# A change to a kernel

A Trainium2 kernel in Tile. Each change is traced through the code before it is run; then its result is given, and at the end why.

## The inputs

From the reference program:

~~~python
D_MODEL = 1024
BATCH = 1
SEQ = 1024
DEPTH = 1
DEC_BATCH = 8
DEC_SEQ = 8
PAST_LEN = 4096
PAGE_SIZE = 128
N_HEADS = 8
N_KV_HEADS = 2
HEAD_DIM = 64
GQA_GROUP = N_HEADS // N_KV_HEADS
WINDOW = 128
ATTN_WIDTH = N_HEADS * HEAD_DIM
KV_WIDTH = N_KV_HEADS * HEAD_DIM
SCALE = HEAD_DIM ** -0.5
HG_HEADS = 4
HG_DK = 128
HG_DV = 128
HG_KEY_WIDTH = HG_HEADS * HG_DK
HG_WIDTH = HG_HEADS * HG_DV
HG_CHUNK = 64
MIX_WIDTH = ATTN_WIDTH + HG_WIDTH
IN_SPLITS = [ATTN_WIDTH, KV_WIDTH, KV_WIDTH, HG_KEY_WIDTH, HG_KEY_WIDTH, HG_WIDTH, HG_WIDTH]
IN_WIDTH = sum(IN_SPLITS)
D_FF = 2816
EPS = 1e-6
kernel_name = "hymba_swa_sink_hgrn2_macaron_step"
_drawn_inputs = setup_inputs
def setup_inputs(seed: int = 0) -> dict:
    key = jax.random.key(seed)
    ks = jax.random.split(key, 24)
    f32 = jnp.float32
    win_buf = min(WINDOW, PAST_LEN)
    def nrm(k, shape, scale):
        return jax.random.normal(k, shape, f32) * scale
    def gain(k, shape):
        return 1.0 + 0.02 * jax.random.normal(k, shape, f32)
    return {
        "x_prompt": nrm(ks[0], (BATCH, SEQ, D_MODEL), 1.0),
        "x_sample": nrm(ks[1], (DEC_BATCH, DEC_SEQ, D_MODEL), 1.0),
        "cache_k_win": nrm(ks[2], (DEPTH, DEC_BATCH, win_buf, N_KV_HEADS, HEAD_DIM), 1.0),
        "cache_v_win": nrm(ks[3], (DEPTH, DEC_BATCH, win_buf, N_KV_HEADS, HEAD_DIM), 1.0),
        "state_hgrn": nrm(ks[4], (DEPTH, DEC_BATCH, HG_HEADS, HG_DK, HG_DV), 0.5),
        "w_in": nrm(ks[5], (DEPTH, D_MODEL, IN_WIDTH), D_MODEL ** -0.5),
        "b_in": nrm(ks[6], (DEPTH, IN_WIDTH), 0.02),
        "attn_sinks": nrm(ks[7], (DEPTH, N_HEADS), 0.5),
        "attn_out_norm": gain(ks[8], (DEPTH, ATTN_WIDTH)),
        "hg_lb_logits": nrm(ks[9], (DEPTH + 1, HG_KEY_WIDTH), 0.1),
        "hg_out_norm": gain(ks[10], (DEPTH, HG_DV)),
        "w_out": nrm(ks[11], (DEPTH, MIX_WIDTH, D_MODEL), MIX_WIDTH ** -0.5),
        "ffn1_w_gu": nrm(ks[12], (DEPTH, D_MODEL, 2 * D_FF), D_MODEL ** -0.5),
        "ffn1_w_down": nrm(ks[13], (DEPTH, D_FF, D_MODEL), D_FF ** -0.5),
        "ffn2_w_gu": nrm(ks[14], (DEPTH, D_MODEL, 2 * D_FF), D_MODEL ** -0.5),
        "ffn2_w_down": nrm(ks[15], (DEPTH, D_FF, D_MODEL), D_FF ** -0.5),
        "norm_ffn1_pre": gain(ks[16], (DEPTH, D_MODEL)),
        "norm_ffn1_post": gain(ks[17], (DEPTH, D_MODEL)),
        "norm_mix_pre": gain(ks[18], (DEPTH, D_MODEL)),
        "norm_mix_post": gain(ks[19], (DEPTH, D_MODEL)),
        "norm_ffn2_pre": gain(ks[20], (DEPTH, D_MODEL)),
        "norm_ffn2_post": gain(ks[21], (DEPTH, D_MODEL)),
    }
def setup_inputs(seed=0):
    import zlib
    import numpy as np
    out = dict(_drawn_inputs(seed))
    spreads = {}
    factors = {'attn_sinks': 8.0,
     'attn_out_norm': 18.904,
     'hg_out_norm': 26.673,
     'norm_ffn1_pre': 3.224,
     'norm_ffn1_post': 4.64,
     'norm_mix_post': 11.33,
     'norm_ffn2_pre': 20.51,
     'norm_ffn2_post': 34.126}
    for name, (base, spread) in spreads.items():
        noise = np.random.default_rng([zlib.crc32(name.encode()), seed]).standard_normal(out[name].shape)
        drawn = base * np.exp(spread * noise) if base else spread * noise
        out[name] = __import__('jax').numpy.asarray(drawn.astype(out[name].dtype))
    for name, factor in factors.items():
        out[name] = (out[name] * factor).astype(out[name].dtype)
    return out
~~~

## The kernel

This version passes the check below. Parts that the changes do not touch are left out, as marked.

~~~python
from contextlib import ExitStack, nullcontext
import concourse.bass as bass
import concourse.tile as tile
from concourse import mybir
from concourse._compat import with_exitstack
from concourse.masks import make_identity
F32 = mybir.dt.float32
F32R = mybir.dt.float32r
I32 = mybir.dt.int32
U8 = mybir.dt.uint8
BF16 = mybir.dt.bfloat16
AF = mybir.ActivationFunctionType
# ... lines 13 to 15 left out
P = 128
D = 1024
# ... lines 18 to 34 left out
NRAW = 3
# ... lines 36 to 40 left out
def tile_step(ctx: ExitStack, tc: tile.TileContext, A: dict, O: list):
    nc = tc.nc
    V, S, G, PE = nc.vector, nc.scalar, nc.gpsimd, nc.tensor
    cp = ctx.enter_context(tc.tile_pool(name="cp", bufs=1))
    pp = ctx.enter_context(tc.tile_pool(name="pp", bufs=1))
    ps = ctx.enter_context(tc.tile_pool(name="ps", bufs=1, space=PSUM))
    dr = ctx.enter_context(tc.tile_pool(name="dr", bufs=1, space=DRAM))
    cnt = [0]
    def uid(s):
        cnt[0] += 1
        return f"{s}_{cnt[0]}"
    def mmbank(s="mm"):
        return ps.tile([P, 512], F32, tag="mm", bufs=4, name=uid(s))
    def axbank(s="ax"):
        return ps.tile([P, 512], F32, tag="ax", bufs=4, name=uid(s))
    def hslot(n):
        w = WIDTH[n]
        return pp.tile([P, 4, w], F32R, tag=f"h{w}", bufs=8 if w == 384 else 4, name=uid("h"))
    def big(dt=F32, shape=(P, 4, 384)):
        return pp.tile(list(shape), dt, tag="big", bufs=12, name=uid("big"))
    class Ahead:
        def __init__(self, loads, n=2):
            self.loads, self.ready, self.n = list(loads), [], n
        def fill(self, n=None):
            while self.loads and len(self.ready) < (self.n if n is None else n):
                self.ready.append(self.loads.pop(0)())
# ... lines 67 to 71 left out
    def rawslot(shape=(P, KC, P)):
        return pp.tile(list(shape), F32, tag="raw", bufs=NRAW, name=uid("raw"))
# ... lines 74 to 76 left out
    def tick():
        for name in list(streams):
# ... lines 79 to 85 left out
    def need(name):
        st = streams.pop(name, None)
        if st is not None:
            for _ in st[0]:
# ... lines 90 to 117 left out
    def mix_consts():
# ... lines 119 to 123 left out
        G.affine_select(band, band, pattern=[[1, 256]], compare_op=ALU.is_ge, fill=NEG,
                        base=0, channel_multiplier=-1)
        G.affine_select(band, band, pattern=[[-1, 256]], compare_op=ALU.is_ge, fill=NEG,
# ... lines 127 to 131 left out
        tmp = pp.tile([P, 8, P], I32, tag="big", bufs=12, name="mtmp")
        tf = pp.tile([P, 8, P], F32, tag="big", bufs=12, name="mtmpf")
        col, row, x = tmp[:, 0], tmp[:, 1], tmp[:, 2]
        G.iota(col, pattern=[[1, P]], base=0, channel_multiplier=0)
        G.iota(row, pattern=[[0, P]], base=0, channel_multiplier=1)
# ... lines 137 to 143 left out
        for i, h in enumerate(LEVELS[2:]):
# ... lines 145 to 152 left out
        tm2 = pp.tile([P, 4, 136], I32, tag="big", bufs=12, name="mtmp2")
        tf2 = pp.tile([P, 4, 136], F32, tag="big", bufs=12, name="mtmpf2")
        G.iota(tm2[:, 0], pattern=[[1, 136]], base=0, channel_multiplier=0)
        V.tensor_copy(tf2[:, 0], tm2[:, 0])
        G.iota(tm2[:, 1, 0:1], pattern=[[0, 1]], base=0, channel_multiplier=1)
# ... lines 158 to 174 left out
    def rsqrt(y, x, wk):
        t, q = wk
        def square():
            if y.shape[-1] == 1:
# ... lines 179 to 188 left out
    def root(y, x):
        G.tensor_tensor(y, x, mhalf[:y.shape[0], :y.shape[-1]], op=ALU.pow)
    def small():
        return pp.tile([P, 4, 8], F32, tag="small", bufs=10, name=uid("sm"))
    made = {}
    def split(hi, lo, src, lo_eng=None):
        made['S'] = S.copy(hi, src).ins
        (lo_eng or V).tensor_tensor(lo, src, hi.bitcast(F32), op=ALU.subtract)
    def load_w(src, pool, tag, bufs, shape=(P, KC, P)):
        raw = rawslot(shape)
        nc.sync.dma_start(raw, src)
        hi = pool.tile(list(shape), F32R, tag=tag, bufs=bufs, name=uid(tag + "h"))
        lo = pool.tile(list(shape), F32R, tag=tag, bufs=bufs, name=uid(tag + "l"))
        split(hi, lo, raw)
# ... lines 203 to 205 left out
    def load_up(w, c0):
        return load_w(wsrc(w, c0), pp, "wsp", 8)
    def mm3(out, a, b, first, last, resume=False):
        PE.matmul(out, a[0], b[0], start=first, stop=False, skip_group_check=resume)
        PE.matmul(out, a[0], b[1], start=False, stop=False, skip_group_check=resume)
        return PE.matmul(out, a[1], b[0], start=False, stop=last, skip_group_check=resume).ins
# ... lines 212 to 216 left out
    def proj_tok(banks, wt, h, n, ks):
        for i, bank in enumerate(banks):
            r = rows_of(n, i)
            for k2, k in enumerate(ks):
# ... lines 221 to 227 left out
    def tmp2(name, shape=(P, 512)):
        return pp.tile(list(shape), F32, tag="t2", bufs=8, name=uid(name))
    def mean_root(ss, dst=None):
        w = ss.shape[-1]
# ... lines 232 to 234 left out
        made = PE.matmul(x, omean, ss, start=True, stop=True)
# ... lines 236 to 238 left out
        V.tensor_tensor(t, x, t, op=ALU.mult)
        V.scalar_tensor_tensor(y, t, -3.0 * RS ** 2, y, op0=ALU.add, op1=ALU.mult)
        S.activation(t, y, AF.Square)
        V.tensor_tensor(t, x, t, op=ALU.mult)
# ... lines 243 to 250 left out
    def bcast_steps(part, w, out, add=None):
        ss = tmp2("ss")
        for d in range(KC):
# ... lines 254 to 258 left out
            sum_squares(G if add else V, ss[:, :w], sq[:, :w], d)
# ... lines 260 to 268 left out
        out.append(rb)
        yield
    def post_t(y, xsrc, gpost, xdst=None):
# ... lines 272 to 276 left out
        for d in range(KC):
# ... lines 278 to 281 left out
            G.tensor_tensor(part(d), part(d), xt[:, :w], op=ALU.add)
# ... lines 283 to 287 left out
    def pre_t(y, gpre, h):
# ... lines 289 to 294 left out
        for d in range(KC):
# ... lines 296 to 299 left out
            split(hi, lo, t[:, :w], G)
# ... lines 301 to 333 left out
    def post_n(n, y, sm, xsrc, xdst=None):
        def load(i):
            t = [tmp2("xt") for _ in range(2)]
# ... lines 337 to 352 left out
    def pre_n(n, y, gpre, h, dst):
# ... lines 354 to 371 left out
        for d in range(KC):
            bank = axbank("tr")
            for i in range(3):
                r = rows_of(n, i)
                PE.transpose(bank[:, i * P:i * P + r], y[d // 4][:r, i, (d % 4) * P:(d % 4) * P + P],
# ... lines 377 to 388 left out
        V.tensor_tensor(lo, src, hi.bitcast(F32), op=ALU.subtract)
# ... lines 390 to 404 left out
    def pre_s(n, y, gpre, part, SF, dst=None):
# ... lines 406 to 417 left out
        for kh in range(2):
            a = big()
            part[n].append(a)
            for k in range(4):
                bank = axbank("tr")
                for i in range(3):
                    PE.transpose(bank[:, i * P:(i + 1) * P], y[kh][:, i, k * P:(k + 1) * P], ident)
# ... lines 425 to 437 left out
        V.tensor_tensor(s1, a21, a22, op=ALU.add)
        yield
        V.tensor_tensor(s2, s1, a11, op=ALU.subtract)
        yield from factor(SF, 6, s2)
        V.tensor_tensor(a21, a11, a21, op=ALU.subtract)
        yield from factor(SF, 5, s1)
        V.tensor_tensor(a12, a12, s2, op=ALU.subtract)
# ... lines 445 to 453 left out
        for hf in range(2):
# ... lines 455 to 458 left out
    def load_first(ws):
        w = WIDTH[0]
        x = [big(F32, (P, 4, w)), big(F32, (P, 4, w))]
        raws = [big(F32, (P, KC, P)) for _ in ws]
# ... lines 463 to 480 left out
    def pre_first(x, gpre, h, raws, wts):
        w = WIDTH[0]
        spare = axbank()
        for _ in range(WARM):
            warm = PE.matmul(spare[:, :P], ones, ones, start=True, stop=True).ins
        tiles = [None] * len(raws)
        h[0] = new_h(0)
        last = {"PE": warm}
# ... lines 489 to 495 left out
        def weight(n, k, m, e="V"):
            if k == 0:
                tiles[n] = [pp.tile([P, KC, P], F32R, tag="wsp", bufs=8, name=uid("w")) for _ in range(2)]
# ... lines 499 to 502 left out
            with after(e):
                order(e, (V if e == "V" else G).tensor_tensor(lo[:, ks], raw[:, ks], hi[:, ks].bitcast(F32),
# ... lines 505 to 511 left out
                order("V", V.scalar_tensor_tensor(lo, x_part(d), g, hi.bitcast(F32), op0=ALU.mult, op1=ALU.subtract))
        def products(bank, n, ks):
            for k in ks:
                with after("PE"):
                    last["PE"] = mm3(bank[:, :w], (tiles[n][0][:, k, :], tiles[n][1][:, k, :]), hcol(h[0], k, w),
# ... lines 517 to 527 left out
        for k in (0, 4):
# ... lines 529 to 533 left out
            weight(1, k, 4, "G" if k else "V")
# ... lines 535 to 550 left out
        with after("PE"), after("V"), after("S"):
            made = mean_root(ss, rb)
        order("PE", made[0])
# ... lines 554 to 566 left out
    def make_ffn(wgu, wdn, h, tag):
# ... lines 568 to 616 left out
        def factor(u, m):
# ... lines 618 to 626 left out
            if m == 6:
                comb("t1", b12, b11)
                src = comb("t2", b22, sm_["t1"])
            elif m == 7:
                src = comb("t3", b22, b12)
            elif m == 4:
                src = comb("t4", b21, sm_["t2"])
            else:
                src = {1: b11, 2: b21, 3: b22, 5: sm_.get("t1"), 8: b12}[m]
            if m in (1, 2, 3, 8):
                w = pp.tile([P, 2, 512], F32R, tag="wsp", bufs=8, name=uid("w"))
            else:
                w = f.pool.tile([P, 2, 512], F32R, tag="wf", bufs=4, name=uid("w"))
            split(w[:, 0], w[:, 1], src)
# ... lines 641 to 687 left out
        def right_load(u):
            k = f.units[u - 1][0]
            t1, t2_ = [big(F32, (P, 3, 512)) for _ in range(2)]
# ... lines 691 to 705 left out
        def in_place(m, k, t):
            if m in halves:
                hi = pp.tile([P, 512], F32R, tag="t2", bufs=8, name=uid("fh"))
                split(hi, t.bitcast(F32R), t)
# ... lines 710 to 725 left out
        def begin(units):
# ... lines 727 to 735 left out
            for i, (kind, u, m) in enumerate(st):
                if kind == "p" and m in (1, 2, 6, 5, 7):
                    f.todo.append((i, u, m))
# ... lines 739 to 742 left out
        def prepare(i):
            while f.todo and f.todo[0][0] <= i + AHEAD:
                _, u, m = f.todo.pop(0)
                factor(u, m)
        def up(hooks={}):
            for i, (kind, u, m) in enumerate(f.steps):
# ... lines 749 to 767 left out
        def begin_down():
            W[0] = Ahead([lambda k=k, hf=hf: load_w(wdn[k * 256:(k + 1) * 256, hf * 512:hf * 512 + 512].rearrange(
                "(k p) m -> p k m", p=P), pp, "wsp", 8, (P, 2, 512)) for hf in range(2) for k in range(NK)])
            def act(k):
                t = kept_tile(k).rearrange("p (k l) w -> p k l w", k=2)[:, :, :, :WIDTH[0]]
                raw = f.pool.tile([P, 2, WIDTH[0]], F32, tag="wf", bufs=4, name=uid("ar"))
                nc.sync.dma_start(raw, acts[:, 2 * k:2 * k + 2])
                split(t[:, :, 1], t[:, :, 0], raw)
# ... lines 776 to 779 left out
        def down(last=None):
# ... lines 781 to 785 left out
            for hf in range(2):
                banks = [mmbank() for _ in range(4)]
                for kp in range(NK):
                    wt = W[0].next()
                    if hf == 0:
                        kept.append(AC[0].next())
# ... lines 792 to 794 left out
                    for i, bank in enumerate(banks):
# ... lines 796 to 806 left out
        def begin_pair(ms, inner):
            def weight(m, ks):
                n, k0 = len(ks), ks[0]
                if m in halves:
                    hi, lo = [pp.tile([P, 2, 512], F32R, tag="wsp", bufs=8, name=uid("w")) for _ in range(2)]
# ... lines 812 to 821 left out
                hi, lo = [pp.tile([P, 2, 512], F32R, tag="wsp", bufs=8, name=uid("w")) for _ in range(2)]
                split(hi[:, :n], lo[:, :n], raw[:, :n])
                return hi, lo
            def act(m, ks):
                n, k0 = len(ks), ks[0]
                t = hslot(1).rearrange("p (k l) w -> p k l w", k=2)
                if inner:
                    raw = f.pool.tile([P, 2, 384], F32, tag="wf", bufs=4, name=uid("ar"))
                else:
                    raw = pp.tile([P, 2, 384], F32, tag="h384", bufs=8, name=uid("ar"))
                nc.sync.dma_start(raw[:, :n], FA[:, k0:k0 + n, SLOT[m]])
                split(t[:, :n, 1], t[:, :n, 0], raw[:, :n])
# ... lines 834 to 838 left out
        def put(m, i, bank):
# ... lines 840 to 844 left out
            elif m == 6:
                V.tensor_tensor(y1[1][:, i], bank, y1[0][:, i], op=ALU.add)
                G.tensor_copy(y2[0][:, i], y1[1][:, i])
# ... lines 848 to 854 left out
            elif m == 7:
                add(y2[0])
                G.tensor_tensor(y2[1][:, i], y2[1][:, i], y2[0][:, i], op=ALU.add)
            else:
                add(y2[0])
        def pair(ms, inner=True, each=None, last=None, late=1):
            if ms not in W:
                begin_pair(ms, inner)
            for m in ms:
                if m in (1, 6, 5):
                    for n in {1: (1,), 6: (1, 2), 5: (2,)}[m]:
                        f.ys.setdefault(n, []).append(big(F32, (P, 3, 512)))
                banks = [mmbank() for _ in range(3)]
                cut = len(GROUPS) - (late if m == ms[-1] else 1)
                for gs in [GROUPS[g:g + 1] for g in range(cut)] + [GROUPS[cut:]]:
# ... lines 870 to 873 left out
                    for i, bank in enumerate(banks):
                        ts = slice(i * P, (i + 1) * P)
                        for g, ks in enumerate(gs):
                            if i == 0:
                                ops.append((W[ms].next(), AC[ms].next()))
                            wt, a = ops[g]
                            for k2, k in enumerate(ks):
# ... lines 881 to 888 left out
                    for _ in gs:
# ... lines 890 to 901 left out
    def mixing(tp, h):
        w_in, w_out = A["w_in"], A["w_out"][0]
        def t2(shape=(P, 512)):
            return tmp2("t2", shape)
# ... lines 906 to 910 left out
        of = tmp2("own", (P, 4, 32))
        G.memset(of, 1.0)
        G.affine_select(of, of, pattern=[[-8, 4], [1, 32]], compare_op=ALU.is_ge, fill=0.0, base=0,
                        channel_multiplier=0)
        G.affine_select(of, of, pattern=[[8, 4], [-1, 32]], compare_op=ALU.is_ge, fill=0.0, base=7,
                        channel_multiplier=0)
        G.tensor_copy(own, of)
        Z, KX, VN, MT, M = {}, {}, {}, {}, {}
# ... lines 919 to 923 left out
        def w_in_units(n):
# ... lines 925 to 935 left out
            kx = KX[n] = tp.tile([P, 512], F32, tag="kx", bufs=2, name=uid("kx"))
            vn = VN[n] = tp.tile([P, 4, P], F32, tag="vn", bufs=2, name=uid("vn"))
            if n == 0:
                G.memset(kx[:, 64:P], 0.0)
            else:
                q0 = P * NPB[n - 1]
                G.tensor_copy(kx[:, :P], KX[n - 1][:, q0:q0 + P])
                G.tensor_copy(vn[:, 0], VN[n - 1][:, NPB[n - 1]])
            tr(Z_K, kx[:, P:P + w])
            vt = t2()
# ... lines 946 to 950 left out
            for i in range(nb):
                r = rows_of(n, i)
                PE.transpose(bank[:r, i * P:(i + 1) * P], vt[:, i * P:i * P + r], ident)
# ... lines 954 to 973 left out
            banks = [mmbank() for _ in range(nb)]
            if n == 0:
                both_parts = []
                for kh in range(2):
                    t = pp.tile([P, 4, 2, NS], F32R, tag="t2", bufs=8, name=uid("hs"))
                    for l in range(2):
                        S.copy(t[:, :, l], h[0][l][kh][:, :, 256:320])
                    both_parts.append(t)
            for kk in range(4):
                wt = load_w(A["w_val"][kk].rearrange("p (k m) -> p k m", k=2), pp, "wsp", 8, (P, 2, 512))
                proj_tok(banks[:NPB[n]], wt, h[n], n, (2 * kk, 2 * kk + 1))
                if n == 0:
                    for k2 in range(2):
                        k = 2 * kk + k2
                        st = both_parts[k // 4][:, k % 4].rearrange("p l t -> p (l t)")
                        for l in range(2):
                            PE.matmul(banks[2], st, wt[l][:, k2], start=k == 0 and l == 0, stop=k == KC - 1 and l == 1)
# ... lines 991 to 994 left out
            if n == 0:
                t = t2()
                S.copy(t[:NS], banks[2][NS:])
                G.tensor_tensor(t[:NS], t[:NS], bhi[:NS], op=ALU.add)
# ... lines 999 to 1010 left out
        def finish_attn(n, o, r, sl):
# ... lines 1012 to 1020 left out
            for c in range(4):
                PE.transpose(b4[:, c, :r], o[:r, c * P:(c + 1) * P], ident[:r, :r])
            put_mix(n, 0, sl, b4[:, :, :r])
            yield
        def attn_block(n, b):
# ... lines 1026 to 1028 left out
            of_ = t2()
# ... lines 1030 to 1037 left out
            for pr in range(2):
                pt, banks = [], [axbank("sc")[:, :384].rearrange("p (i c) -> p i c", i=2) for _ in range(2)]
                for i in range(2):
                    for hq in halves:
                        k0 = b * P + 64 * hq
                        for g in range(2):
                            PE.matmul(banks[g][rows(hq), i, cs],
                                      zq[rows(g), 2 * pr + i, b * P + 64 * hq:b * P + 64 * hq + 64],
                                      kx[rows(g), k0 + cs.start:k0 + cs.stop], start=True, stop=True)
                for g in range(2):
                    pt.append(t2())
                    p = pt[g][:, 64:448].rearrange("p (i c) -> p i c", i=2)
                    G.memset(pt[g][rows(0), 448:], 0.0)
                    G.memset(pt[g][rows(1), :64], 0.0)
# ... lines 1052 to 1068 left out
                pT, tb2 = [], [axbank("pT").rearrange("p (g i s q) -> p g i s q", g=2, i=2, s=2) for _ in range(2)]
                for i in range(2):
                    for g in range(2):
                        for slot, at in ((0, (0, 64)), (1, (128, -64))):
                            for hq in halves:
                                if not first or slot != hq:
                                    c = 64 + 192 * i + at[hq]
                                    PE.transpose(tb2[hq][:, g, i, slot], pt[g][rows(hq), c:c + P],
                                                 ident[rows(hq), rows(hq)])
                for hq in halves:
                    t = t2((P, 2, 2, 2, 64))
                    ss = slice(1 - hq, 2 - hq) if first else slice(0, 2)
                    (S.copy if hq else V.tensor_copy)(t[:, :, :, ss], tb2[hq][:, :, :, ss])
                    pT.append(t)
                yield
                ob = [axbank("pv")[:, :256].rearrange("p (i h q) -> p i h q", i=2, h=2) for _ in range(2)]
                for turn in TURNS:
                    for g in range(2):
                        for par, (hq, blk) in enumerate(turn):
                            if (hq, blk) in pieces:
                                alone = (hq, blk) in ((0, 1), (1, 1))
                                PE.matmul(ob[par][rows(g), :, hq], vn[rows(par), b + (blk + hq) // 2, rows(g)],
# ... lines 1091 to 1105 left out
            tb = axbank("pvT")
            for m in range(4):
                PE.transpose(tb[:, m * P:(m + 1) * P], of_[:, m * P:(m + 1) * P], ident)
            o = t2()
            V.tensor_tensor(o.rearrange("p (g m d) -> p m g d", g=2, m=4),
                            tb.rearrange("p (m g d) -> p m g d", m=4, g=2),
                            mx[:, 3].rearrange("p (g m) -> p m g", g=2).unsqueeze(3).to_broadcast([P, 4, 2, 64]),
                            op=ALU.mult)
            yield from finish_attn(n, o, P, slice(b * P, (b + 1) * P))
        def intra(n, res):
            z, w, pw = Z[n], WIDTH[n], NPB[n] * P
            K, Q, f = [z[i] for i in ("k", "hq", "f")]
            pool_d = big()
            D = pool_d.rearrange("p a t -> p (a t)")
            At = big(F32, (P, 3, 4, P))
            G.memset(At, 0.0)
            C = tp.tile([P, 3, 4, 32], F32, tag="cm", bufs=1, name=uid("cm"))
            Ds, off = [f[:, :, :w]], 0
            for h in (1, 2, 4, 8, 16, 32, 64):
                nx = (w if h <= 4 else pw) // (2 * h)
                Dv = Ds[-1][:, :, :2 * nx].rearrange("p a (x e) -> p a x e", e=2)
                Ds.append(D[:, off:off + 4 * nx].rearrange("p (a x) -> p a x", a=4))
                G.tensor_tensor(Ds[-1], Dv[:, :, :, 0], Dv[:, :, :, 1], op=ALU.mult)
                off += 4 * nx
            def parts(h):
                return [(P, slice(0, 3))] if n else [(P, slice(0, 2))] + ([(NS, slice(2, 3))] if h <= 4 else [])
            def blocks(s, h):
                b5 = axbank(s)[:, :384].rearrange("p (b a t) -> p b a t", b=3, a=4)
                for r, bs in parts(h):
                    for b in range(bs.start, bs.stop):
                        for a in range(4):
                            for i in range(r // 32):
                                cs = slice(b * P + 32 * i, b * P + 32 * i + 32)
                                PE.matmul(b5[32 * i:32 * i + 32, b, a], K[:, a, cs], Q[:, a, cs],
# ... lines 1140 to 1142 left out
            for r, bs in parts(1):
                V.tensor_tensor(C[:r, bs], b5[:r, bs], ident32[:r].unsqueeze(1).unsqueeze(1).to_broadcast(
                    [r, bs.stop - bs.start, 4, 32]), op=ALU.mult)
            V.tensor_tensor(Q[:, :, :w], Q[:, :, :w], f[:, :, :w], op=ALU.mult)
            yield
            for h in reversed(LEVELS):
                if h <= 16:
                    b5 = blocks("lv", h)
                    for r, bs in parts(h):
                        nb = 4 * (bs.stop - bs.start)
                        V.copy_predicated(C[:r, bs].rearrange("p b a t -> p (b a) t"),
                                          lmask[h][:r].unsqueeze(1).to_broadcast([r, nb, 32]),
                                          b5[:r, bs].rearrange("p b a t -> p (b a) t"))
                        if (r, h) in ((NS, 4), (P, 16)):
                            for i in range(r // 32):
                                ds = slice(32 * i, 32 * i + 32)
                                G.tensor_copy(At[ds, bs, :, ds], C[ds, bs])
                elif h == 64:
                    b4 = axbank("l64")[:, :NPB[n] * 128].rearrange("p (b a t) -> p b a t", b=NPB[n], a=2)
                    for b in range(NPB[n]):
                        for a in range(4):
                            hf = slice(64 * (a % 2), 64 * (a % 2) + 64)
                            PE.matmul(b4[hf, b, a // 2], K[:, a, b * P:b * P + 64], Q[:, a, b * P + 64:b * P + P],
# ... lines 1166 to 1168 left out
                else:
                    per = 3
                    for b0 in range(0, NPB[n], per):
                        bs = range(b0, min(b0 + per, NPB[n]))
                        b4 = axbank(f"l{h}")[:, :per * 4 * h].rearrange("p (b a t) -> p b a t", b=per, a=4)
                        for b in bs:
                            for a in range(4):
                                for c in range(0, P, 2 * h):
                                    t = b * P + c
                                    PE.matmul(b4[c:c + h, b - b0, a], K[:, a, t:t + h],
                                              Q[:, a, t + h:t + 2 * h], start=True, stop=True)
# ... lines 1180 to 1183 left out
                Qv, Kv = [t[:, :, :cols].rearrange("p a (x u) -> p a x u", u=2 * h) for t in (Q, K)]
                Dv = Ds.pop(0)[:, :, :2 * nx].rearrange("p a (x e) -> p a x e", e=2)
                V.tensor_tensor(Qv[:, :, :, h:], Qv[:, :, :, h:], Dv[:, :, :, 0:1].to_broadcast([P, 4, nx, h]),
                                op=ALU.mult)
                for xs in [slice(0, 1), slice(1, nx)] if h == 64 else [slice(0, nx)]:
                    G.tensor_tensor(Kv[:, :, xs, :h], Kv[:, :, xs, :h],
                                    Dv[:, :, xs, 1:2].to_broadcast([P, 4, xs.stop - xs.start, h]), op=ALU.mult)
# ... lines 1191 to 1193 left out
            res.update(At=At, Q=Q, K=K, D=Ds[0], D8=Ds8)
        def finish_hgrn(n, bank, r, c0):
            sm = small()
            o = t2((P, 4, P))
# ... lines 1198 to 1202 left out
            V.tensor_tensor(o[:r], b4[:r], sm[:r, 1, :4].unsqueeze(2).to_broadcast([r, 4, P]), op=ALU.mult)
# ... lines 1204 to 1206 left out
            tb = axbank("hT").rearrange("p (a t) -> p a t", a=4)
            for a in range(4):
                PE.transpose(tb[:, a, :r], o[:r, a], ident[:r, :r])
            m = t2((P, 4, P))
            V.tensor_tensor(m[:, :, :r], tb[:, :, :r], Z[n]["g"][:, :, c0:c0 + r], op=ALU.mult)
            put_mix(n, 1, slice(c0, c0 + r), m[:, :, :r])
            yield
        def finish_samples(n, bank, r, c0):
            sm = small()
            o = t2((P, 2, P))
# ... lines 1217 to 1221 left out
            V.tensor_tensor(o, b2, sm[:, 1, :2].unsqueeze(2).to_broadcast([P, 2, P]), op=ALU.mult)
# ... lines 1223 to 1225 left out
            tb = axbank("hT")[:, :256].rearrange("p (f t) -> p f t", f=2)
            for f in range(2):
                PE.transpose(tb[:, f], o[:, f], ident)
            m = t2((P, 4, r))
            V.tensor_tensor(m, tb.rearrange("p f (e t) -> p (f e) t", e=2), Z[n]["g"][:, :, c0:c0 + r], op=ALU.mult)
            put_mix(n, 1, slice(c0, c0 + r), m)
            yield
        def hgrn_block(n, b):
# ... lines 1234 to 1239 left out
            At, Q, K, D = [M[n][i] for i in ("At", "Q", "K", "D")]
            cs = slice(c0, c0 + P)
            tb = axbank("kT").rearrange("p (a t) -> p a t", a=4)
            for a in range(4):
                PE.transpose(tb[:, a], K[:, a, cs], ident)
            kn = t2((P, 4, P))
            S.copy(kn, tb)
# ... lines 1247 to 1250 left out
            for a in range(4):
                PE.matmul(ob[:, a * P:(a + 1) * P], At[:, b, a], z["v"][:, b, a * P:(a + 1) * P],
                          start=True, stop=first)
                if not first:
                    PE.matmul(ob[:, a * P:(a + 1) * P], Q[:, a, cs], st[:, a], start=False, stop=True)
            yield
            ub = axbank("u").rearrange("p (a t) -> p a t", a=4)
            for a in range(4):
                PE.matmul(ub[:, a], kn[:, a], z["v"][:, b, a * P:(a + 1) * P], start=True, stop=True)
            if first:
                V.tensor_copy(st, ub)
            else:
                for a in range(4):
                    V.scalar_tensor_tensor(st[:, a], st[:, a], D[:, a, b:b + 1], ub[:, a],
                                           op0=ALU.mult, op1=ALU.add)
            yield from finish_hgrn(n, ob, P, c0)
        def sample_attn():
            n = 0
            zq, kx, vn = Z[n]["q"], KX[n], VN[n]
            def cached(src, hb):
                t = tmp2("kv", (P, 4, P))
                nc.sync.dma_start(t, A[src][0, 4 * hb:4 * hb + 4].rearrange("b w g d -> w b (g d)"))
                return t
            vsc = dr.tile([NS, P], F32, name="vsc")
            nc.sync.dma_start(vsc, vn[:NS, 3])
            vnew = tmp2("vnew", (P, 512))
            vnew2 = tmp2("vnew", (P, 512))
            vnb = [vnew, vnew2]
            for hb in range(2):
                nc.sync.dma_start(vnb[hb][:8].rearrange("j (b c) -> j b c", b=4),
                                  vsc[32 * hb:32 * hb + 32].rearrange("(b j) c -> j b c", b=4))
            keys = big(F32, (P, 8, 136))
            nc.sync.dma_start(keys[:, :, :P], A["cache_kT"].rearrange("p (b t) -> p b t", b=8))
            V.tensor_copy(keys[:, :, P:], kx[:, P + 256:P + 320].rearrange("p (b t) -> p b t", b=8))
            qs = t2((P, 8, 4, 8))
            V.tensor_copy(qs.rearrange("p b m t -> p m b t"),
                          zq[:, :, 256:320].rearrange("p m (b t) -> p m b t", b=8))
            yield
            osc = dr.tile([4, P, 64], F32, name="osc")
            for hb in range(2):
                vc = cached("cache_v_win", hb)
                for g in range(2):
                    bank = axbank("ssc")
                    for i in range(4):
                        PE.matmul(bank[32 * i:32 * i + 32, :136],
                                  qs[64 * g:64 * g + 64, 4 * hb + i].rearrange("p m t -> p (m t)"),
                                  keys[64 * g:64 * g + 64, 4 * hb + i], start=True, stop=True)
                    p = t2((P, 136))
                    sm = small()
                    V.tensor_tensor_reduce(out=p, in0=bank[:, :136], in1=smask, op0=ALU.add, op1=ALU.max,
                                           scale=1.0, scalar=NEG, accum_out=sm[:, 0, 0:1])
                    snk = ssink[:, g:g + 1]
                    V.scalar_tensor_tensor(sm[:, 0, 1:2], sm[:, 0, 0:1], 0.125, snk, op0=ALU.mult, op1=ALU.max)
                    V.tensor_tensor(sm[:, 0, 2:3], snk, sm[:, 0, 1:2], op=ALU.subtract)
                    V.tensor_scalar(sm[:, 0, 3:4], sm[:, 0, 1:2], -1.0, None, op0=ALU.mult)
                    S.activation(sm[:, 0, 2:3], sm[:, 0, 2:3], AF.Exp)
                    S.activation(p, p, AF.Exp, bias=sm[:, 0, 3:4], scale=0.125, accum_out=sm[:, 1, 0:1])
                    V.tensor_tensor(sm[:, 1, 1:2], sm[:, 1, 0:1], sm[:, 0, 2:3], op=ALU.add)
                    V.reciprocal(sm[:, 1, 2:3], sm[:, 1, 1:2])
                    yield
                    bank = axbank("spT")
                    PE.transpose(bank[:, :P], p[:, :P], ident)
                    PE.transpose(bank[:8, P:2 * P], p[:, P:136], ident)
                    pT = t2((P, 2, P))
                    V.tensor_copy(pT[:, 0], bank[:, :P])
                    V.tensor_copy(pT[:8, 1], bank[:8, P:2 * P])
                    yield
                    ob = axbank("spv")
                    for i in range(4):
                        PE.matmul(ob[32 * i:32 * i + 32, :64], pT[:, 0, 32 * i:32 * i + 32],
                                  vc[:, i, g * 64:g * 64 + 64], start=True, stop=False, skip_group_check=True)
                    for i in range(4):
                        c = i * P + g * 64
                        PE.matmul(ob[32 * i:32 * i + 32, :64], pT[:8, 1, 32 * i:32 * i + 32],
                                  vnb[hb][:8, c:c + 64], start=False, stop=True, skip_group_check=True)
                    o = t2((P, 64))
                    V.tensor_scalar(o, ob[:, :64], sm[:, 1, 2:3], None, op0=ALU.mult)
                    nc.sync.dma_start(osc[2 * g + hb], o)
                    yield
            o = t2()
            for b in range(8):
                for g in range(2):
                    nc.sync.dma_start(
                        o[8 * b:8 * b + 8, 256 * g:256 * g + 256].rearrange("t (m d) -> t m d", m=4),
                        osc[2 * g + b // 4, 32 * (b % 4):32 * (b % 4) + 32].rearrange("(m t) d -> t m d", m=4))
            yield
            yield from finish_attn(n, o, NS, slice(256, 320))
        def sample_hgrn():
            n, c0, r = 0, 256, NS
# ... lines 1340 to 1352 stand in the diff
                sts, qms = [], []
                for a in (2 * f, 2 * f + 1):
                    st = big(F32, (P, 8, P))
                    nc.sync.dma_start(st, A["state_hgrn"][0][:, a].rearrange("b k v -> k b v"))
                    qm = t2((P, 2, 4, 32))
                    G.tensor_tensor(qm, Q[:, a].rearrange("p (f t) -> p f t", f=2).unsqueeze(2).to_broadcast(
                        [P, 2, 4, 32]), own.unsqueeze(1).to_broadcast([P, 2, 4, 32]), op=ALU.mult)
                    sts.append(st)
                    qms.append(qm)
                vb = t2((P, 4, P))
# ... lines 1363 to 1368 stand in the diff
                    a = 2 * f + e
                    for hf in range(2):
                        PE.matmul(of[sr[2 * e + hf]], At[:r, a, sr[hf]], z["v"][:r, 2, a * P:(a + 1) * P],
                                  start=True, stop=False, skip_group_check=True)
                for b in range(4):
                    for e in range(2):
                        for hf in range(2):
                            PE.matmul(of[sr[2 * e + hf]], qms[e][:, hf, b], sts[e][:, 4 * hf + b], start=False,
                                      stop=b == 3, skip_group_check=True)
                for e in range(2):
                    G.tensor_tensor(sts[e], sts[e], D[:, 2 * f + e].unsqueeze(2).to_broadcast([P, 8, P]), op=ALU.mult)
                yield
                for hf in range(2):
# ... lines 1382 to 1389 stand in the diff
                        yield
                for e in range(2):
                    nc.sync.dma_start(O[7][0][:, 2 * f + e].rearrange("b k v -> k b v"), sts[e])
                yield
            yield from finish_samples(n, ob, r, c0)
        def kv_out(n):
            kx, vn = KX[n], VN[n]
            if n == 0:
                nc.sync.dma_start(O[8], kx[:, P + 256:P + 256 + NS])
                nc.sync.dma_start(O[9], vn[:NS, 3])
            else:
                nc.sync.dma_start(O[2], kx[:, P + 256:P + 256 + P])
                nc.sync.dma_start(O[3], vn[:, 3])
            yield
        def both(*gens):
            gens = list(gens)
            while gens:
                for g_ in list(gens):
                    if next(g_, "end") == "end":
                        gens.remove(g_)
                    else:
                        yield
        def chain(*gens):
            for g_ in gens:
                yield from g_
        def mixer(n):
            MT[n] = new_h(n)
            at = [attn_block(n, b) for b in range(NPB[n])]
            M[n] = {}
            hg = [intra(n, M[n])] + [hgrn_block(n, b) for b in range(NPB[n])]
            if n == 0:
                at = at + [sample_attn(), kv_out(0)]
                hg = hg + [sample_hgrn()]
            if n == 2:
                at.append(kv_out(2))
            yield from both(chain(*hg), chain(*at))
            if n == 2:
                nc.sync.dma_start(O[4][0, 0].rearrange("h k v -> k h v"), state[0])
        def w_out_units(n, ys, sums):
            w = WIDTH[n]
            if n == 0:
                y = ys[n] = [big(), big()]
                for d in range(KC):
                    wt = load_w(w_out[:, d * P:(d + 1) * P].rearrange("(k p) m -> p k m", p=P), pp, "wsp", 8)
                    bank = mmbank()
                    proj(bank[:, :w], wt, MT[n], w, range(4))
                    tick()
                    proj(bank[:, :w], wt, MT[n], w, range(4, 8))
                    S.copy(y[d // 4][:, d % 4, :w], bank[:, :w])
                    tick()
                return
            y = ys[n] = [big(F32, (P, 3, 512)), big(F32, (P, 3, 512))]
            sm = sums[n] = small()
            wts = Ahead([lambda kk=kk, hf=hf: load_w(w_out[
                kk * 256:(kk + 1) * 256, hf * 512:hf * 512 + 512].rearrange("(k p) m -> p k m", p=P),
                pp, "wsp", 8, (P, 2, 512)) for hf in range(2) for kk in range(4)])
            for hf in range(2):
                banks = [mmbank() for _ in range(3)]
                for kk in range(4):
                    wt = wts.next()
                    proj_tok(banks, wt, MT[n], n, (2 * kk, 2 * kk + 1))
                    tick()
                    tick()
                g = gain_row(A["norm_mix_post"], None, hf)
                for i in range(3):
                    S.activation(junk, banks[i], AF.Square, scale=D ** -0.5,
                                 accum_out=sm[:, 0, 4 * hf + i:4 * hf + i + 1])
                    S.copy(y[hf][:, i], banks[i])
                for i in range(3):
                    V.tensor_tensor(y[hf][:, i], y[hf][:, i], g, op=ALU.mult)
        return w_in_units, mixer, w_out_units
    def seq(*gens):
        for g_ in gens:
            yield from g_
    RM = [0.88, 1.08, 1.24]
    RA0, RA1, RB0, RB1 = 1.2, 0.75, 0.6, 0.8
    HEAD1, HEAD2 = 9, (4, 13, 22)
    PA, PB, PC = (1, 6, 2), (5, 3), (7, 4)
    def units(k0):
        return [(k + h * NK, k >= k0) for k in [*range(k0, NK), *range(k0)] for h in range(2)]
# ... lines 1470 to 1501 left out
    with tc.tile_pool(name="f1", bufs=1) as tp:
        f1.pool = tp
        for j in first[3:]:
            stored = f1.up0(j, w0)
            if j in XAT:
                with tc.issue_after(stored):
                    xs.append(load_x(len(xs)))
# ... lines 1509 to 1530 left out
    with tc.tile_pool(name="mx", bufs=1) as tp:
# ... lines 1532 to 1565 left out
    def ready_half():
# ... lines 1567 to 1569 left out
        xr = tail["x"] = [big(F32, (P, 3, 512)) for _ in range(2)]
        for hf in range(2):
# ... lines 1572 to 1576 left out
        for i in range(3):
            G.tensor_tensor(y[:, i], y[:, i], gb[1], op=ALU.mult)
# ... lines 1579 to 1592 left out
        for hf, src in ((0, yg), (1, y[1][:, i])):
            V.scalar_tensor_tensor(src, src, sm[:, 1, 0:1], tail["x"][hf][:, i], op0=ALU.mult, op1=ALU.add)
            (nc.scalar if hf else nc.sync).dma_start(O[0][t0:t0 + P, hf * 512:hf * 512 + 512], src)
    with tc.tile_pool(name="f2", bufs=1) as tp:
# ... lines 1597 to 1613 left out
def _laid_out(inputs):
# ... lines 1615 to 1624 left out
    paired = np.array(heads + list(range(512, 2816)))
# ... lines 1626 to 1649 left out
def kernel(**inputs):
# ... lines 1651 to 1655 left out
    for name, a in _laid_out(inputs).items():
        arrays[f"in_{name}_dram"] = a
        A[name] = nc.dram_tensor(f"in_{name}_dram", a.shape, mybir.dt.from_np(a.dtype), kind="ExternalInput").ap()
    for i, shape in enumerate(_OUTS):
        O.append(nc.dram_tensor(f"out_{i}_dram", shape, F32, kind="ExternalOutput").ap())
# ... lines 1661 to 1664 left out
~~~

## The check

Each version is built for the chip and then run in the instruction-level simulator with its race detector on. The run must end, and the outputs must be finite and agree with the reference within bounds. A version can fail by a data race, a semaphore race, a deadlock, NaN or inf, wrong values, a read of memory that it has not written, or a refusal by the build. The simulator fills memory that was never written with NaN and refuses most reads of bytes that still belong to an earlier tile. Tile gives a tile its slot at its first write; tiles of one tag take their slots in the order in which the code first writes them, while other ready work may be reordered; a deadlock over slots is found when the kernel is built. The race detector takes semaphore waits and drains, with what follows from them, as order. Queue order serves between TensorE's matmuls and transposes, except in the row-tile case below; on another engine it does not order a compute instruction's write after an earlier compute instruction's read, whatever the distance. It also counts as data races, when nothing orders them, two engines on one PSUM bank and 32-partition quadrant, reads included; two matmuls from different row tiles of one tiling mode into one bank and quadrant; and two Pool instructions in which different Q7 cores both read or both write the same 16 partitions, the cores being counted from each operand's start partition. A wait on an engine's compute instruction covers its earlier compute instructions. Most reads of SBUF or PSUM bytes last written under another tensor's name are refused, padding included.

## Change 1, to the kernel above

~~~diff
--- before.py
+++ after.py
@@ -1340,13 +1340,15 @@
             z = Z[n]
             At, Q, K, D = [M[n][i] for i in ("At", "Q", "K", "D8")]
             At, Q, K, D = At[:, 2], Q[:, :, c0:c0 + r], K[:, :, c0:c0 + r], D[:, :, c0 // 8:(c0 + r) // 8]
+            def parts(shape):
+                return [pp.tile(list(shape), F32R, tag="t2", bufs=8, name=uid("sp")) for _ in range(2)]
             ks = t2((P, 4, r))
             S.copy(ks, K)
             tb = axbank("skT")[:, :256].rearrange("p (f t) -> p f t", f=2)
             for f in range(2):
                 PE.transpose(tb[:, f], ks[:, 2 * f:2 * f + 2].rearrange("p e t -> p (e t)"), ident)
-            kn = t2((P, 2, P))
-            V.tensor_copy(kn, tb)
+            kn = parts((P, 2, P))
+            split(*kn, tb)
             ob = axbank("sav")
             sr = [slice(32 * hf, 32 * hf + 32) for hf in range(4)]
             for f in range(2):
@@ -1363,6 +1365,8 @@
                 for rs, c in ((slice(0, NS), 256 * f), (slice(NS, P), P * f)):
                     V.tensor_tensor(vb[rs], z["v"][rs, 2, c:c + P].unsqueeze(1).to_broadcast([NS, 4, P]),
                                     seqm[rs].unsqueeze(2).to_broadcast([NS, 4, P]), op=ALU.mult)
+                vr = parts((P, 4, P))
+                split(*vr, vb)
                 yield
                 of = ob[:, f * P:(f + 1) * P]
                 for e in range(2):
@@ -1382,8 +1386,11 @@
                     ubs = []
                     for e in range(2):
                         ub = axbank("su").rearrange("p (b t) -> p b t", b=4)
-                        PE.matmul(ub, kn[sr[2 * e + hf], f], vb[sr[2 * e + hf]], start=True, stop=True)
                         ubs.append((ub, sts[e][:, 4 * hf:4 * hf + 4]))
+                    for i, (x, v) in enumerate(((0, 0), (0, 1), (1, 0))):
+                        for e in range(2):
+                            rs = sr[2 * e + hf]
+                            PE.matmul(ubs[e][0], kn[x][rs, f], vr[v][rs], start=i == 0, stop=i == 2)
                     for ub, sl in ubs:
                         V.tensor_tensor(sl, sl, ub, op=ALU.add)
                     if hf == 0:
~~~

### Trace

1. The hunks, in order.
 - Hunk 1 adds a helper `parts(shape)` giving two F32R tiles of tag `"t2"`, `bufs=8`. `kn` becomes a hi/lo pair filled by `split(*kn, tb)` from the `skT` PSUM bank.
 - Hunk 2 adds `vr = parts((P, 4, P))` and `split(*vr, vb)` once per `f`: two more `"t2"` tiles.
 - Hunk 3 takes both `su` banks before any matmul. One fp32 matmul per `e` becomes three F32R matmuls per bank, over (hi,hi), (hi,lo), (lo,hi).

2. Is `split(*kn, tb)` legal? `S.copy(hi, src)` is a ScalarE read of PSUM into SBUF, and the subtract is a VectorE instruction with one PSUM input (`tb`) and one SBUF input (`hi`). The PSUM page of the Trainium skill allows VectorE at most one tensor input from PSUM, and that is met. The two engines share a bank, but the subtract reads `hi`, so it follows the copy. The dtypes are those `load_w` uses: F32R out, `hi.bitcast(F32)` in.

3. Are all bytes written before they are read? `tb[:, 0]` and `tb[:, 1]` are each written by a transpose of [64, 2·64 = 128], so both `kn` tiles are full. `vb` is written at rows 0–63 and 64–127 over all 4·128 columns, so `vr` is full too. The names read are the names written.

4. The matmul operands. For `f=0, hf=0`: `e=0` takes rows 0–31, `e=1` takes rows 64–95. For `hf=1` the rows are 32–63 and 96–127. `kn[x][rs, f]` is [32, 128] and `vr[v][rs]` is [32, 4, 128], 512 moving columns, into one full 2 KiB bank. Start partitions are multiples of 32 and agree between the operands.

5. Do two row tiles meet in one bank? Bank `ubs[0][0]` receives only rows `sr[hf]`, and bank `ubs[1][0]` only `sr[2 + hf]`. The alternating order over `e` puts neighbouring matmuls in different banks. Each bank opens with `start=i == 0` and closes at `i == 2`, so neither group clears the other's bits. The products omit only lo·lo, a second-order term. Conflict and values are both clear.

6. The slots of tag `"t2"`. `tmp2` and `t2` both draw on `tag="t2", bufs=8`, whatever their `name`. Thus in `sample_attn` the tiles `vc` (from `cached`), `vnew`, `vnew2`, `qs`, `p`, `pT` and `o` share the eight slots with `sample_hgrn`. The two generators are interleaved by `yield from both(chain(*hg), chain(*at))`.

7. Which of these are held long? In `sample_attn` with `hb=0`: `vnew` is needed until the `spv` matmuls of `g=1`, `vnew2` until `hb=1`, `qs` until the last `ssc`, `vc` until the `spv` matmuls of `g=1`. That is 4 slots, held while `pT` tiles must still be given out. Can `qs` go early? Its later reads write `ssc` banks of tag `"ax"`, which come after the `spT` and `spv` banks of the same tag; those wait on `p` and `pT`. It stays held. In `sample_hgrn`, `kn` lasts until the last `su` of `f=1`: formerly 1 slot, now 2.

8. Which free themselves? `qm` is released by the `of` matmuls, which need no further `"t2"` tile. `p` is released by its transposes and `pT` by the `spv` matmuls. These can run ahead while a slot is awaited, so they do not count towards a cycle. Formerly `vb` was of this kind: it was read only by the `su` matmuls. Old worst case of held tiles: 4 + 1 + `vb` = 6, with room left.

9. Does the new `vb` still free itself? `split(*vr, vb)` reads `vb` in `S.copy(hi, src)` and again in the subtract that first writes `lo`. So `vb` cannot go before `vr[1]` has its slot, and `vr[0]` is read by that subtract and by `su`. All three must be held at once: 3 slots. With `hb=0` open: `vnew`, `vnew2`, `qs`, `vc` (4) + `kn` (2) + `vb`, `vr[0]`, `vr[1]` (3) = 9 against 8.

10. Is the ninth really stuck? `vr[1]` waits for a slot. `kn` hi and lo wait for `su`, which needs `vr[1]`. `vb` and `vr[0]` wait for the subtract into `vr[1]`. `vc` and `vnew` wait for `spv` of `g=1`, whose `pT` is first written after `vr[1]` in tag order when that code comes later. `vnew2` and `qs` wait behind the same chain. That closes a cycle.

11. Does the interleaving reach that window? `sample_attn` steps: step 0 makes `vnew`, `vnew2`, `qs`; step 1 makes `vc` and `p`; the `pT` of `g=1` comes in step 5. `sample_hgrn` splits `vb` of `f=0` in its step 0 and, after four yields (after the `D` multiply, after `hf == 0`, after the state DMA, and the first one), `vb` of `f=1` in its step 4. `hg` goes first in each round. With the generators starting in the same round, the `f=0` split sees 3 + 2 + 3 = 8, which fits. The `f=1` split at round 4 sees `vc` of `hb=0` with the `pT` of `g=1` still to come: 9.

12. How sensitive is this to the start? If `sample_hgrn` starts s rounds after `sample_attn`, the splits fall at s and s+4; a split in rounds 2 to 5 closes the cycle, so s from −2 to 5 does. In `hb=1`, `vnew` is gone and the sum is 8. The yields of `attn_block`, `intra` and `hgrn_block` stand partly in omitted lines, so s cannot be counted exactly. Each `hg` and `at` prefix spans an intra plus two blocks against two blocks of two `pr` passes, which makes nearby starts plausible. Other `"t2"` users stepped around `tick()` only add pressure.

13. Weighing. Operands, PSUM groups, row tiles, written bytes and numerics close. The open fault is slot demand on `"t2"`: the chain `vb` → `vr[1]` plus two `kn` tiles needs nine of eight slots while the first cached half is in attention. It would be found when the kernel is built. The forecast is a deadlock over slots, with the unprinted yield counts as the doubt.

Verdict before the run: it deadlocks (chance of passing: 33 in 100).

### Result

The version deadlocked.

~~~text
DeadlockException: Deadlock detected!
Tile t2_1325_9027 (needed by I-9029, InstCustomDveAnt from kernel.py::1300) is waiting for a slot of tag 't2' of pool 'pp' (bufs=8); all of that tag's slots are held by kv_1323_9020, sp_1266_8682, sp_1267_8683, sp_1314_8955, sp_1315_8956, t2_1308_8929, vnew_1305_8922, vnew_1306_8923.
Tile big_1455_9841 (needed by I-9842, InstMemset from kernel.py::1121) is waiting for a slot of tag 'big' of pool 'pp' (bufs=12); all of that tag's slots are held by big_1012_7034, big_1038_7183, big_1282_8778, big_1307_8926, big_1309_8944, big_1311_8948, big_1327_9037, big_1365_9291, big_1366_9298, big_1399_9500, big_1426_9675, big_859_6081.
Tile wsph_1491_10264 (needed by I-10266, InstTensorCopy from kernel.py::195) is waiting for a slot of tag 'wsp' of pool 'pp' (bufs=8); all of that tag's slots are held by wsph_1447_9819, wsph_1466_9947, wsph_1471_10031, wsph_1480_10137, wspl_1448_9820, wspl_1467_9948, wspl_1472_10032, wspl_1481_10138.
Tile raw_1512_10551 (needed by I-10552, InstDMACopy from kernel.py::199) is waiting for a slot of tag 'raw' of pool 'pp' (bufs=3); all of that tag's slots are held by raw_1490_10262, raw_1495_10346, raw_1504_10456.
If the tiles on a line above must be live at the same time, raise bufs= for their tag or give some of them another tag.
  line 1668, in kernel: with tile.TileContext(nc, schedule_with_timeline_sim=True) as tc:
~~~

## Trying a fix

On the `t2` line, `t2_1325_9027`, the first `p` of `sample_attn` (`V.tensor_tensor_reduce`), lacks a slot. The eight are held by `vnew_1305`, `vnew_1306`, `qs` (`t2_1308`), `vc` (`kv_1323`), `kn` (`sp_1266`, `sp_1267`) and `vr` (`sp_1314`, `sp_1315`). `vr[1]` got its slot, so step 10's cycle is not this one, and step 8 wrongly dismissed `p`. `vr` waits for the `f=1` `su` matmuls, whose `ax` banks come partly after `spT`; `spT` reads `p`. The change set this off: `kn` and `vb` held two slots there, `kn` and `vr` hold four. The other lines likely follow. A repair can lower the count without spending space: both `kn` halves fit one 2 KiB slot, and `vnew2` need not exist before `hb=1`. Together they restore six holders before `p`, as formerly.

~~~diff
--- before.py
+++ after.py
@@ -1274,10 +1274,4 @@
             vsc = dr.tile([NS, P], F32, name="vsc")
             nc.sync.dma_start(vsc, vn[:NS, 3])
-            vnew = tmp2("vnew", (P, 512))
-            vnew2 = tmp2("vnew", (P, 512))
-            vnb = [vnew, vnew2]
-            for hb in range(2):
-                nc.sync.dma_start(vnb[hb][:8].rearrange("j (b c) -> j b c", b=4),
-                                  vsc[32 * hb:32 * hb + 32].rearrange("(b j) c -> j b c", b=4))
             keys = big(F32, (P, 8, 136))
             nc.sync.dma_start(keys[:, :, :P], A["cache_kT"].rearrange("p (b t) -> p b t", b=8))
@@ -1290,4 +1284,7 @@
             for hb in range(2):
                 vc = cached("cache_v_win", hb)
+                vnew = tmp2("vnew", (P, 512))
+                nc.sync.dma_start(vnew[:8].rearrange("j (b c) -> j b c", b=4),
+                                  vsc[32 * hb:32 * hb + 32].rearrange("(b j) c -> j b c", b=4))
                 for g in range(2):
                     bank = axbank("ssc")
@@ -1323,5 +1320,5 @@
                         c = i * P + g * 64
                         PE.matmul(ob[32 * i:32 * i + 32, :64], pT[:8, 1, 32 * i:32 * i + 32],
-                                  vnb[hb][:8, c:c + 64], start=False, stop=True, skip_group_check=True)
+                                  vnew[:8, c:c + 64], start=False, stop=True, skip_group_check=True)
                     o = t2((P, 64))
                     V.tensor_scalar(o, ob[:, :64], sm[:, 1, 2:3], None, op0=ALU.mult)
@@ -1348,6 +1345,6 @@
             for f in range(2):
                 PE.transpose(tb[:, f], ks[:, 2 * f:2 * f + 2].rearrange("p e t -> p (e t)"), ident)
-            kn = parts((P, 2, P))
-            split(*kn, tb)
+            kn = pp.tile([P, 2, 2, P], F32R, tag="t2", bufs=8, name=uid("sp"))
+            split(kn[:, 0], kn[:, 1], tb)
             ob = axbank("sav")
             sr = [slice(32 * hf, 32 * hf + 32) for hf in range(4)]
@@ -1391,5 +1388,5 @@
                         for e in range(2):
                             rs = sr[2 * e + hf]
-                            PE.matmul(ubs[e][0], kn[x][rs, f], vr[v][rs], start=i == 0, stop=i == 2)
+                            PE.matmul(ubs[e][0], kn[rs, x, f], vr[v][rs], start=i == 0, stop=i == 2)
                     for ub, sl in ubs:
                         V.tensor_tensor(sl, sl, ub, op=ALU.add)
~~~

Before `p` the holders become `vnew`, `qs`, `vc`, one `kn` tile and two `vr` tiles: six, so `p` and one more tile fit. No byte of SBUF is added, since `[P, 2, 2, P]` fills exactly one slot. The matmul values and row tiles are unchanged. The remaining risks are left-out users of `t2` that need several tiles at once, and a later value or race fault that the build error hid. Chance of passing: 82 in 100.

The patched version passed the check.

The run confirms that the two parts of the patch, the single `kn` tile and the later `vnew`, together remove the slot deadlock and that no other fault showed behind it; the patched version was not run on a chip. The patch cures the fault for the check and keeps the three split products. It gives up the early load of both `vnew` tiles, which now start inside the `hb` loop. By count either part alone leaves seven holders and one slot for `p`, but neither was run alone.

## Why change 1 failed

The rule that decides: tiles of one tag are first written in code order, so a tile that waits for a slot also holds back whatever stands behind its readers in another tag's order. Here the link between the two generators is tag `ax`; the message names only slots. The word "partly" in the text on the fix is wrong: the `f=1` split stands in the round of the first `p`, the first `spT` in the next round, and the `su` banks of `f=1` only in the two rounds after that, so all four come after that `spT`. Before the change, `kn` and `vb` took one slot each, which left two of the eight free when `p` was due.

On a chip. The build stops while the instructions are being ordered, so no program exists and nothing reaches a chip.

The trace in hindsight. The forecast was right, by a partly wrong route: steps 6 and 7 found the shared tag and the long-held tiles, but the wrong tile was said to wait.

Step 3: "a transpose of [64, 2·64 = 128]" is false: the operand taken from `ks`, which has `P` partitions, is [128, 128]; the tiles are full all the same. Step 8: "so they do not count towards a cycle" is false for `p`: it holds no slot yet, but its wait for one closes the cycle. "Formerly `vb` was of this kind" is false too: the `su` matmuls that freed the `vb` of `f=1` cannot run ahead of `spT`, so it counts as held. Step 9's `vb` in "= 9 against 8" is false for this cycle: `vb` is no holder, and the sum is 4 + 2 + 2 with `p` ninth. Step 11: "the `f=0` split sees 3 + 2 + 3 = 8" is false for that start: `hg` goes first in each round, so `vnew`, `vnew2` and `qs` come after that split. Step 12: "so s from −2 to 5 does" leaves out the real start: by the ids, the `f=1` split came one round after `qs`, so s = −3. Step 13 repeats the wrong chain.

To carry over. When a change adds long-lived tiles to a tag shared by interleaved generators, add the next short-lived tile of the other generator to the held count, and check whether the holders' release stands behind it in another tag's first-write order.
